# A change to a kernel

A Trainium2 kernel in raw Bass. Each change is traced through the code before it is run; then its result is given, and at the end why.

## The inputs

From the reference program:

~~~python
D_MODEL = 1024
BATCH = 1
SEQ = 512
DEPTH = 1
HEAD_DIM = 64
N_ATT_HEADS = 12
ATT_WIDTH = N_ATT_HEADS * HEAD_DIM
DILATED_PATTERNS = ((128, 1), (512, 4), (2048, 16))
ATT_BLOCK = 128
SSM_EXPAND = 2
SSM_INNER = SSM_EXPAND * D_MODEL
SSM_HEAD_DIM = 64
SSM_HEADS = SSM_INNER // SSM_HEAD_DIM
SSM_GROUPS = 8
SSM_STATE = 128
SSM_CONV = 4
SSM_CHUNK = 128
CONV_DIM = SSM_INNER + 2 * SSM_GROUPS * SSM_STATE
FFN_HIDDEN = 4 * D_MODEL
N_BRANCHES = 2
IN_SPLITS = (ATT_WIDTH, ATT_WIDTH, ATT_WIDTH, SSM_INNER, CONV_DIM, SSM_HEADS, N_BRANCHES * D_MODEL)
IN_PROJ_WIDTH = sum(IN_SPLITS)
RMS_EPS = 1e-6
D_MIX = D_MODEL
D_CONV = D_MIX // 2
D_RET = D_MIX - D_CONV
N_RET_HEADS = 4
RET_HEAD_DIM = D_RET // N_RET_HEADS
CONV_WIDTH = 31
CHUNK = 128
D_FF = ((8 * D_MODEL // 3 + 255) // 256) * 256
D_PLE = 256
ROPE_BASE = 10000.0
EPS = 1e-6
D_IN = 2 * D_CONV + 4 * D_RET
_drawn_inputs = setup_inputs
def setup_inputs(seed=0):
    out = dict(first_inputs(seed))
    for name, value in second_inputs(seed + 1).items():
        if name != "x":
            out[name + "_2"] = value
    return out
def setup_inputs(seed=0):
    import zlib
    import numpy as np
    out = dict(_drawn_inputs(seed))
    spreads = {}
    factors = {'b_gate': 8.0,
     'mix_pre_norm_2': 6.559,
     'conv_dw_b_2': 22.25,
     'conv_ln_w_2': 46.185,
     'conv_ln_b_2': 46.036,
     'mix_post_norm_2': 33.197,
     'ffn_pre_norm_2': 41.984,
     'ffn_post_norm_2': 174.815,
     'ple_post_norm_2': 200.0}
    for name, (base, spread) in spreads.items():
        noise = np.random.default_rng([zlib.crc32(name.encode()), seed]).standard_normal(out[name].shape)
        drawn = base * np.exp(spread * noise) if base else spread * noise
        out[name] = __import__('jax').numpy.asarray(drawn.astype(out[name].dtype))
    for name, factor in factors.items():
        out[name] = (out[name] * factor).astype(out[name].dtype)
    return out
~~~

## The kernel

This version passes the check below. Parts that the changes do not touch are left out, as marked.

~~~python
from collections import namedtuple
import numpy as np
import concourse.bass as bass
from concourse import mybir
F32 = mybir.dt.float32
F32R = mybir.dt.float32r
ALU = mybir.AluOpType
ACT = mybir.ActivationFunctionType
P = 128
T = 512
D = 1024
C8 = D // P
# ... lines 13 to 19 left out
S_HEADS, GROUPS, S_INNER, S_STATE = 32, 8, 2048, 128
# ... lines 21 to 39 left out
for _c in range(C8):
    MIX_ORDER += [("sp", _c)] + ([("gs", _c + 2)] if _c + 2 < C8 else [])
# ... lines 42 to 44 left out
for _n, _job in enumerate(MIX_ORDER):
    JOBS[_job] = Job(_u, {"ap": PAIRS, "sp": 2 * TILES}.get(_job[0], TILES), _n % 2, _outs[_n % 2])
    _outs[_n % 2] += 1
    _u += 2 if _job[0] == "sp" else 1
# ... lines 49 to 67 left out
ROW_AT = {n: (8, 12, 48) if n == ROW["ln"] else (0, 4, 40) for n in ROW.values()}
# ... lines 69 to 84 left out
for _name, (_t, _n, _p, _q, _) in PHASES.items():
# ... lines 86 to 94 left out
VEC = {}
_at = 0
for _name, _n in (("pre1", 8), ("post1", 8), ("fpre1", 8), ("fpost1", 8), ("gate_b", 16), ("ssm_norm", 16),
# ... lines 98 to 101 left out
    VEC[_name] = _at
    _at += _n
NVEC = _at
STATS = {}
_q, _k = 0, 0
for _name, _n, _squares in (("pre1", 1, 8), ("post1", 2, 9), ("fpre1", 0, 8), ("fpost1", 2, 9),
# ... lines 108 to 111 left out
SUMMED = {"pre1": 0, "fpre1": 1, "pre2": 2, "fpre2": 3, "fpost2": 4}
# ... lines 113 to 118 left out
class Turn:
    def __init__(self, name, i=0, first=0):
        _, self.slots, *self.outs, self.ends = PHASES[name]
# ... lines 122 to 140 left out
def block_program(nc, weights, x, p, vectors, constants, att_tables, ret_tables, acs_dram, out):
# ... lines 142 to 165 left out
    tiny = place("tiny", [P, 64])
    diag = place("diag", [P, T])
    sq = place("sq", [P, 2, T])
    pre1_w = place("pre1_w", [P, C8])
# ... lines 170 to 173 left out
    K = 1024
# ... lines 175 to 191 left out
    acs_h = place("acs_h", [S_HEADS, T], at=g_at + 12 * K)
# ... lines 193 to 196 left out
    k_t = [place(f"k_t{n}", [P, T], at=g_at + (24 + 2 * n) * K) for n in range(2)]
# ... lines 198 to 241 left out
    ps = [nc.alloc_psum_tensor(f"bank{i}", [P, T], F32) for i in range(8)]
# ... lines 243 to 252 left out
    x_landed = [sem(f"x_landed{c}") for c in range(C8 // 2)]
# ... lines 254 to 256 left out
    sq_ready, sq_used = sem("sq_ready"), sem("sq_used")
    var_ready, sd_ready = sem("var_ready"), sem("sd_ready")
    factor_ready, rb_ready = sem("factor_ready"), sem("rb_ready")
    n_ready, u_hi_ready, u_ready = sem("n_ready"), sem("u_hi_ready"), sem("u_ready")
    x_ready = sem("x_ready")
    def v(name, k=0, n=1):
        return vec[:, VEC[name] + k:VEC[name] + k + n]
    def chunk(a, c):
        return a(c) if callable(a) else a[:, c, :]
    def x_lo_chunk(c):
        return x_lo[c // 4][:, c % 4, :]
    def mix_lo_chunk(c):
        return mix_lo[c // 4][:, c % 4, :]
    def freed(engine, turn, bank, m):
        engine.wait_ge(out_free[bank], turn.out(bank, m) + 2)
    def ended(engine, turn, j):
        if j < 0:
            engine.wait_ge(out_ready[0], turn.out(0, 0))
            engine.wait_ge(out_ready[1], turn.out(1, 0))
        elif turn.ends[j]:
            bank, m = turn.ends[j]
            engine.wait_ge(out_ready[bank], turn.out(bank, m) + 1)
        else:
            engine.wait_ge(slot_inside, turn.i * 8 + (j - j // 3 + 1))
    def first_bank(i, j):
        return {2: THIRD, 3: FOURTH}.get(j, j % 2) if isinstance(i, int) and i == 0 else j % 2
    block = nc.Block()
    with block:
        @block.sync
        def _(sp):
            stream = weights[0:SLOTS // RING * RING].rearrange("(g r) p n -> g r p n", r=RING)
            def tokens(c):
# ... lines 289 to 295 stand in the diff
            first_slot(1)
            tokens(4)
            tokens(6)
            first_slot(2)
            sp.dma_start(cst[:], constants).then_inc(sem("const_landed"), 16)
            first_slot(3)
            sp.dma_start(vec[:], vectors).then_inc(sem("const_landed"), 16)
            sp.wait_ge(sem("const_landed"), 32)
            sp.dma_start(dist[:], att_tables).then_inc(sem("const_landed"), 16)
            with sp.Fori(1, SLOTS // RING) as g:
                for s in range(RING):
                    sp.wait_ge(lo_done, g * RING + (s + 1 - RING))
                    sp.dma_start(raw[:, s, :], stream[g, s]).then_inc(landed[s], 16)
            for u in range(SLOTS // RING * RING, SLOTS):
                sp.wait_ge(lo_done, u + 1 - RING)
                sp.dma_start(raw[:, u % RING, :], weights[u]).then_inc(landed[u % RING], 16)
            for c in range(C8):
                sp.wait_ge(sem("odd_result_ready" if c % 2 else "result_ready"), c // 2 + 1)
                sp.dma_start(out[:, c, HALF[0]], xs[:, c, HALF[0]]).then_inc(sem("stored"), 16)
            for c in range(0, C8, 2):
                sp.wait_ge(sem("result_ready"), (C8 + c) // 2 + 1)
                sp.dma_start(out[:, c, HALF[1]], xs[:, c, HALF[1]]).then_inc(sem("stored"), 16)
            sp.wait_ge(sem("stored"), 16 * 2 * C8)
        @block.gpsimd
        def _(pool):
            def low_half(slot, n):
                w = slice(n * TILES * P // 2, (n + 1) * TILES * P // 2)
                return nc.gpsimd.tensor_tensor(w_lo[:, slot, w], raw[:, slot, w], w_hi[:, slot, w].bitcast(F32),
                                               ALU.subtract)
            def low_halves(u):
                pool.wait_ge(hi_done, u + 1)
# ... lines 327 to 379 left out
        def _(pe):
            mm = nc.tensor.matmul
            def exact(dst, slot, tile, hi, lo, first, last):
                w = slice(tile * P, tile * P + P)
                mm(dst, w_hi[:, slot, w], hi, start=first, stop=False)
                mm(dst, w_hi[:, slot, w], lo, start=False, stop=False)
                return mm(dst, w_lo[:, slot, w], hi, start=False, stop=last)
# ... lines 387 to 397 left out
            def half_unit(name, slot, c, h, hi, lo):
# ... lines 399 to 404 left out
                elif c > WHOLE:
                    last.then_inc(sem("half_ready"), 1)
            def half_sum(name, h):
                q, _ = STATS[name]
                pe.wait_ge(sq_ready, q + WHOLE + 2 * h + 2)
                parts = [diag[:, HALF[h]], sq[:, 1, HALF[0]], sq[:, 1, HALF[1]], sq[:, 0, HALF[0]]]
# ... lines 411 to 413 left out
                for t in range(2):
                    for n, part in enumerate(parts):
                        last = mm(ms[:, 2 * h + t:2 * h + t + 1], part[:, t * P:(t + 1) * P], ones[:, 0:1],
                                  start=(n == 0), stop=(n == len(parts) - 1))
                last.then_inc(sq_used, 1 + h)
            def half_spread(name, h):
                _, k = STATS[name]
# ... lines 421 to 460 left out
                    pe.wait_ge(out_free[j], turn.out(j, 0) + 1)
                for c in range(TILES):
                    pe.wait_ge(ready, ready0 + c + 1)
                    for j in range(2):
                        last_mm = exact(ps[j][:], turn.slot(j), c, chunk(hi, c), chunk(lo, c), c == 0, c == TILES - 1)
                        if c == TILES - 1:
                            last_mm.then_inc(out_ready[j], 1)
            def wide_sum(name):
                pe.wait_ge(sem("wide_total"), WIDE[name] + 1)
                for t in range(QB):
                    last = mm(ms[:, t:t + 1], diag[:, t * P:(t + 1) * P], ones[:, 0:1], start=True, stop=True)
                last.then_inc(sem("summed"), 1)
            def keep_clock(n, bank=4, cols=T):
                for _ in range(n):
                    mm(ps[bank][:, 0:cols], ones, cst[:, 0:cols], start=True, stop=True)
            def stat_sum(q_end):
                pe.wait_ge(sq_used, q_end)
                for t in range(QB):
                    last = mm(ms[:, t:t + 1], diag[:, t * P:(t + 1) * P], ones[:, 0:1], start=True, stop=True)
                last.then_inc(sem("summed"), 1)
            def stat_broadcast(k):
                pe.wait_ge(factor_ready, k + 1)
                for t in range(QB):
                    last = nc.tensor.transpose(rb[:, t * P:(t + 1) * P], tiny[:, 40 + t:41 + t].broadcast_to([P, P]), ident)
                last.then_inc(rb_ready, 1)
            def raw_tile(name, t, bank=None):
                job = JOBS[name]
                last = exact(ps[job.bank if bank is None else bank][:], job.unit % RING, t, x_hi[:, t, :], x_lo_chunk(t),
                             t == 0, t == TILES - 1)
                if t == TILES - 1:
# ... lines 491 to 496 stand in the diff
                    pe.wait_ge(lo_done, 2)
                elif t < TILES // 2:
                    pe.wait_ge(sem("slot0_half"), 2)
                else:
                    pe.wait_ge(lo_done, 1)
                raw_tile((part, 0), t)
            def first_values():
                pe.wait_ge(lo_done, JOBS["v", 0].unit + 1)
                for t in range(TILES):
                    if t == 2:
                        pe.wait_ge(sem("const_landed"), 32)
                        stat_sum(STATS["pre1"][0] + C8)
                    if t == 5:
                        stat_broadcast(STATS["pre1"][1])
                    raw_tile(("v", 0), t, 7)
            def job_tiles(name, t0, t1):
                job = JOBS[name]
                for t in range(t0, t1):
                    u = job.unit + t // TILES
                    if t % TILES == 0:
                        pe.wait_ge(lo_done, u + 1)
                    if t == 0:
                        pe.wait_ge(out_free[job.bank], job.m + 1)
                    if name in RAW_JOBS:
                        raw_tile(name, t)
                        continue
                    if name == ("v", 1):
                        pe.wait_ge(u_ready, t + 1)
                    if name[0] == "ap":
                        hi, lo = att_hi, att_lo
                        if name[1] == 0:
                            pe.wait_ge(sem("att_split"), t + 1)
                    elif name[0] == "sp":
# ... lines 530 to 537 left out
                    elif t % TILES == TILES - 1:
# ... lines 539 to 543 left out
            def scores(step):
# ... lines 545 to 549 left out
                for h in range(2):
                    rows = slice(h * HEAD, h * HEAD + HEAD)
                    mm(ps[2 + 2 * (step % 2) + h][:, 0:n], q_t[i % 2][rows, s * P:(s + 1) * P], k_t[i % 2][rows, 0:n],
# ... lines 553 to 561 left out
            def attended(step):
# ... lines 563 to 567 left out
                for kb in range(s + 1):
                    for h in range(2):
                        last = mm(ps[7][h * HEAD:(h + 1) * HEAD, s * P:(s + 1) * P],
# ... lines 571 to 582 left out
            def dt_turn():
                evicted(("dt", 0))
                for t in range(QB):
                    last = nc.tensor.transpose(ps[7][:, t * S_HEADS:(t + 1) * S_HEADS], acs_h[:, t * P:(t + 1) * P],
                                               ident[0:S_HEADS, 0:S_HEADS])
                last.then_inc(sem("dt_logits"), 1)
            def decay_sums():
# ... lines 590 to 592 left out
                mm(ps[6][:, 0:P], tri, hd[:, 4, :], start=True, stop=True)
                mm(ps[6][:, P:2 * P], ones, hd[:, 4, :], start=True, stop=True).then_inc(sem("acs_sum"), 1)
# ... lines 595 to 637 left out
            def ssm_group(g, between):
# ... lines 639 to 652 left out
                for t in range(QB):
                    w = slice(t * P, (t + 1) * P)
                    last = mm(ps[5][:, w], post[:, now + 2, w], post[:, now + 3, w], start=True, stop=True)
# ... lines 656 to 661 left out
                for c in range(3):
                    last = mm(ps[2 + c // 2][:, c % 2 * 256:c % 2 * 256 + 256], b_tok[:, c, :], xw[:, c, :],
# ... lines 664 to 666 left out
                for pair in range(2):
# ... lines 668 to 674 left out
                    for c in range(QB):
                        w = slice(c * P, (c + 1) * P)
                        for h in heads:
                            last = mm(ps[6 + pair][h % 2 * HEAD:h % 2 * HEAD + HEAD, w], xd[:, c, h * HEAD:(h + 1) * HEAD],
                                      decay[:, h, w], start=True, stop=(c == 0))
                        if c:
                            for h in heads:
                                last = mm(ps[6 + pair][h % 2 * HEAD:h % 2 * HEAD + HEAD, w],
# ... lines 683 to 687 left out
                for t in range(QB):
                    last = nc.tensor.transpose(ps[7][:, t * P:(t + 1) * P], diag[:, t * P:(t + 1) * P], ident)
# ... lines 690 to 703 left out
            for c in range(C8):
                whole(("sp", c))
# ... lines 706 to 709 left out
            def outputs(name, count, hi, lo, ready, ready0=0):
                for i in range(2):
                    turn = Turn(name, i)
                    for j in range(4):
# ... lines 714 to 716 left out
                        elif 1 < c < count:
# ... lines 718 to 747 left out
            def ret_scores(h):
# ... lines 749 to 751 left out
                for kb in (0, 1, 3, 2):
                    mm(ps[R_BANK[kb]][:, R_OFF[kb]:R_OFF[kb] + T - kb * P], rot_k[:, kb * P:(kb + 1) * P],
# ... lines 754 to 761 left out
            def ret_values(h):
                pe.wait_ge(sem("r_vtok_ready"), h + 1)
                pe.wait_ge(sem("decayed"), 4 * h + 4)
                for kb in range(QB):
                    n = T - kb * P
                    last = mm(ps[7][:, kb * P:T], r_vtok[:, kb, :], r_s[:, S_OFF[kb]:S_OFF[kb] + n],
                              start=(kb == 0), stop=(kb == QB - 1), skip_group_check=True)
                last.then_inc(sem("retained"), 1)
            def ret_sum(h):
                pe.wait_ge(sem("ret_squared"), h + 1)
                for t in range(QB):
                    last = mm(ps[6][:, t:t + 1], sq[:, 0, t * P:(t + 1) * P], ones[:, 0:1], start=True, stop=True)
# ... lines 774 to 782 left out
            def conv_mean(c0, c1):
                for c in range(c0, c1):
                    pe.wait_ge(sem("conv_done"), max(c + 1, 3))
                    last = mm(ps[2][:], ones, cv[:, c, :], start=(c == 0), stop=(c == 3))
                if c1 == 4:
                    last.then_inc(sem("mean_sum"), 1)
            def conv_squares(c0, c1):
                pe.wait_ge(sem("centred"), 4)
                for c in range(c0, c1):
                    pe.wait_ge(sem("centred_squared"), c + 1)
                    for t in range(QB):
                        last = mm(ps[2][:, t:t + 1], ln_t[:, c, t * P:(t + 1) * P], ones[:, 0:1],
# ... lines 795 to 879 left out
            for n in range(C8):
                if n == 1:
                    stat_sum(q + C8)
                elif n == 3:
# ... lines 884 to 901 left out
        def _(act):
# ... lines 903 to 917 left out
            def square(q, c, src, wait_all=False):
                if not isinstance(q, int) or q >= 2:
                    act.wait_ge(sq_used, q if wait_all or c == 0 else q - 1)
                return af(sq[:, c % 2, :], src, ACT.Square).then_inc(sq_ready, 1)
# ... lines 922 to 924 left out
            def round_u(n0):
                for c in range(C8):
                    act.wait_ge(n_ready, n0 + c + 1)
                    af(u_hi[:, c, :], sq[:, c % 2, :], ACT.Copy).then_inc(u_hi_ready, 1)
# ... lines 929 to 933 left out
            def square_two(name, h, src):
                n = STATS[name][0] + WHOLE + 2 * h
                act.wait_ge(sq_used, n - 1)
                af(sq[:, 1, :].rearrange("p (a n) -> p a n", a=2), src, ACT.Square).then_inc(sq_ready, 1)
            def square_one(name, h, src):
                n = STATS[name][0] + WHOLE + 2 * h + 1
                act.wait_ge(sq_used, n - 1)
                af(sq[:, 0, 0:H], src, ACT.Square).then_inc(sq_ready, 1)
            def two_ready(name, h):
                if h:
                    bank, count, _ = tail_counts(name)[6]
                    act.wait_ge(out_ready[bank], count)
                else:
                    act.wait_ge(sem("half_ready"), 2 * HALVED[name] + 1)
            def one_ready(name, h):
                if h:
                    bank, count, _ = tail_counts(name)[7]
                    act.wait_ge(out_ready[bank], count)
                else:
                    act.wait_ge(sem("half_ready"), 2 * HALVED[name] + 2)
            def copy_two(name, h):
                bank = tail_counts(name)[5 + h][0]
                af(y_u[:, WHOLE:C8 - 1, HALF[h]], two_tail[h], ACT.Copy).then_inc(out_free[bank], 1)
            def copy_one(name, h):
                free = out_free[tail_counts(name)[7][0]] if h else sem("half_copied")
                af(y_u[:, C8 - 1, HALF[h]], one_tail[h], ACT.Copy).then_inc(free, 1)
            def outputs(name, stat):
                q, _ = STATS[stat]
                for c in range(WHOLE):
                    turn, j = Turn(name, c // 4), c % 4
                    ahead(turn, j)
                    ready(turn, j % 2, j // 2)
                    square(q + c, c, ps[j % 2][:])
                    af(y_u[:, c, :], ps[j % 2][:], ACT.Copy).then_inc(out_free[j % 2], 1)
            def raw_high(c):
                act.wait_ge(x_landed[c // 2], 16 if c >= 2 else 32)
                af(x_hi[:, c, :], xs[:, c, :], ACT.Identity, scale=pre1_w[:, c:c + 1]).then_inc(sem("x_hi_done"), 1)
            def first_square(c):
                if c >= 2:
                    act.wait_ge(sq_used, c - 1)
                af(ps[4 + c % 2][:], xs[:, c, :], ACT.Square).then_inc(sq_ready, 1)
# ... lines 975 to 980 stand in the diff
            raw_high(0)
            raw_high(1)
            act.wait_ge(landed[0], 16)
            middle = TILES * P // 2
            af(w_hi[:, 0, 0:middle], raw[:, 0, 0:middle], ACT.Copy).then_inc(sem("slot0_half"), 1)
            af(w_hi[:, 0, middle:], raw[:, 0, middle:], ACT.Copy).then_inc(hi_done, 1)
            raw_high(2)
            raw_high(3)
            split(1, 1)
            for c in range(4, C8):
                raw_high(c)
            split(2, 2)
            for c in range(3):
                first_square(c)
            split(3, 3)
            for c in range(3, C8):
                first_square(c)
            stat_root(0)
            def evict(name, dst, **how):
                job = JOBS[name]
                act.wait_ge(out_ready[job.bank], job.m + 1)
                af(dst, ps[job.bank][0:dst.shape[0], :], ACT.Copy, **how).then_inc(out_free[job.bank], 1)
            def refill(name):
                job = JOBS[name]
                act.wait_ge(out_ready[job.bank], job.m + 1)
                split(job.unit + RING, job.unit % RING)
            def k_in(i):
                if i >= 2:
                    act.wait_ge(sem("scores_ready"), 8 * (i - 1))
                evict(("k", i), k_t[i % 2][:])
                refill(("k", i))
            def q_in(i):
                evict(("q", i), q_t[i % 2][:], scale=-float(HEAD) ** -0.5)
                refill(("q", i))
            def v_in(i):
# ... lines 1016 to 1018 left out
                refill(("v", i))
            def exponentials(step):
                n = (step % QB + 1) * P
                for h in range(2):
                    block, b = 2 * (step % 2) + h, (2 * step + h) % 8
                    act.wait_ge(sem("logits_done"), 2 * step + h + 1)
                    af(logits[:, block, 0:n], logits[:, block, 0:n], ACT.Exp, scale=-1.0,
                       bias=tiny[:, 8 + b:9 + b], accum_out=tiny[:, 16 + b:17 + b]).then_inc(sem("exp_done"), 1)
# ... lines 1027 to 1035 left out
            def first_tap(g, j):
# ... lines 1037 to 1044 left out
                at = VEC["conv4"] + (4 * g + j) * (CONV4 + 1)
                af(post[:, 4 * (g % 2) + j, :], ps[job.bank][:], ACT.Identity, scale=vec[:, at + CONV4 - 1:at + CONV4],
                   bias=vec[:, at + CONV4:at + CONV4 + 1]).then_inc(sem("first_tap"), 1)
                refill(group_jobs(g)[j])
# ... lines 1049 to 1053 left out
            def z_tanh(g, j):
                job = JOBS[group_jobs(g)[4 + j]]
                act.wait_ge(out_ready[job.bank], job.m + 1)
                if g >= 2:
                    act.wait_ge(sem("y_gated"), 2 * (g - 2) + j + 1)
                af(zz[:, 2 * (g % 2) + j, :], ps[job.bank][:], ACT.Tanh, scale=0.5).then_inc(sem("z_tanh"), 1)
                refill(group_jobs(g)[4 + j])
            acs_rows = acs_dram.rearrange("(g a h) t -> g a h t", a=2, h=2)
            def load_decays(g, a):
                if g:
                    act.wait_ge(sem("y_done"), 2 * (g - 1) + a + 1)
                act.dma_start(bc[:, 2 * a:2 * a + 2, :], acs_rows[g, a].partition_broadcast(P))\
                    .then_inc(sem(f"bc_landed{a}"), 16)
            def decays(g, a):
                act.wait_ge(sem(f"bc_landed{a}"), 16 * (g + 1))
                af(tiny[:, 24 + 8 * a:32 + 8 * a].rearrange("p (h c) -> p h c", h=2), bc[:, 2 * a:2 * a + 2, P - 1:T:P],
                   ACT.Exp).then_inc(sem("ends_done"), 1)
                heads = (2 * a, 2 * a + 1)
                for h in heads:
                    for c in range(QB):
                        w = slice(c * P, (c + 1) * P)
                        last = af(decay[:, h, w], bc[:, h, w], ACT.Relu, scale=-1.0,
                                  bias=heads_t[:, 1, c, g * HPG + h:g * HPG + h + 1])
                    last.then_inc(sem("decay_gap"), 1)
                for h in heads:
                    act.wait_ge(sem("decay_gap"), g * 4 + h + 1)
                    af(decay[:, h, :], decay[:, h, :], ACT.Exp, scale=-1.0).then_inc(sem("decay_exp"), 1)
                act.wait_ge(sem("ends_done"), 2 * g + a + 1)
                for h in heads:
                    af(bc[:, h, :], bc[:, h, :], ACT.Exp).then_inc(sem("bc_exp"), 1)
            refill(("k", 0))
# ... lines 1085 to 1107 stand in the diff
                    if s == 1:
                        q_in(i + 1)
                    if s == 3:
                        v_in(i + 1)
                elif s < 2:
                    first_tap(0, 2 * s)
                    first_tap(0, 2 * s + 1)
                else:
                    z_tanh(0, s - 2)
                if s == 3:
                    act.wait_ge(sem("attended"), step + 1)
                    af(att_hi[:, i, :], ps[7][:], ACT.Copy).then_inc(sem("att_hi"), 1)
                if step == 2:
                    act.wait_ge(sem("dt_abs"), 1)
                    af(hd[:, 4, :], hd[:, 3, :], ACT.Exp, scale=-1.0).then_inc(sem("dt_exp"), 1)
# ... lines 1123 to 1128 stand in the diff
                    act.wait_ge(sem("acs_ready"), 1)
                    act.dma_start(acs_dram, acs_h[:]).then_inc(sem("acs_stored"), 16)
                if step == 7:
                    af(hd[:, 5, :], hd[:, 5, :], ACT.Exp).then_inc(sem("dt_exp"), 1)
                if step == 12:
                    act.wait_ge(sem("acs_stored"), 16)
                    act.wait_ge(sem("heads_ready"), 1)
                    load_decays(0, 0)
                    load_decays(0, 1)
                if step == 20:
                    decays(0, 0)
                if step == 21:
                    tanh_conv(0, 0)
                    tanh_conv(0, 1)
                if step == 22:
                    tanh_conv(0, 2)
                    decays(0, 1)
            tanh_conv(0, 3)
            def b_tokens(g):
                act.wait_ge(sem("b_turned"), g + 1)
                af(b_tok[:].rearrange("p c n -> p (c n)"), ps[4][:], ACT.Copy).then_inc(sem("b_tok_ready"), 1)
            def first_state(g):
                act.wait_ge(sem("state_sums"), g + 1)
                af(states[:, 0, :], ps[2][:, 0:256], ACT.Copy).then_inc(sem("state0"), 1)
            def y_square(g, j):
                act.wait_ge(sem("y_gated"), g * 2 + j + 1)
                if g:
                    act.wait_ge(sem("ssm_squares"), g)
                af(sq[:, j, :], y_g[:, j, :], ACT.Square).then_inc(sem("y_squared"), 1)
            def ssm_root(g):
                act.wait_ge(sem("ssm_var"), g + 1)
                af(tiny[:, 4:8], tiny[:, 0:4], ACT.Sqrt).then_inc(sem("ssm_sd"), 1)
            def att_output(c):
                evict(("ap", c), att_acc[:, c, :])
                refill(("ap", c))
# ... lines 1164 to 1191 left out
            def gate_a(c):
# ... lines 1193 to 1200 left out
                refill(("ga", c))
            def gate_s(c):
# ... lines 1203 to 1206 left out
                af(sq[:, c % 2, :], ps[job.bank][:], ACT.Tanh, scale=0.5, bias=half[:, C8 + c:C8 + c + 1])\
                    .then_inc(out_free[job.bank], 1)
                refill(("gs", c))
# ... lines 1210 to 1236 left out
            for c in range(C8):
                job = JOBS["sp", c]
# ... lines 1239 to 1244 left out
                af(mix_hi[:, c, :], sq[:, c % 2, :], ACT.Copy).then_inc(sem("mixed_hi"), 1)
# ... lines 1246 to 1325 left out
            q, _ = STATS["fpost1"]
# ... lines 1327 to 1353 left out
            refill(("a", 0))
            glu_value(0)
            refill(("b", 0))
            glu_value(1)
            refill(("a", 1))
            stat_root(STATS["pre2"][1])
            def conv_weight(c, t):
                at = VEC["conv31"] + c * (CONV31 + 1) + t
# ... lines 1362 to 1373 left out
            def head_in(part, h, dst):
# ... lines 1375 to 1379 left out
                refill((part, h))
# ... lines 1381 to 1396 left out
            def ret_square(h):
# ... lines 1398 to 1402 left out
                af(sq[:, 0, :], ps[7][:], ACT.Square).then_inc(sem("ret_squared"), 1)
            def row_root(n):
                act.wait_ge(sem("row_var"), n + 1)
                var, sd, _ = ROW_AT[n]
# ... lines 1407 to 1413 left out
            refill(("b", 1))
            glu_tanh(1)
            refill(("a", 2))
            conv_seed(1)
            refill(("b", 2))
            glu_value(3)
            refill(("a", 3))
            glu_tanh(2)
            refill(("b", 3))
            glu_tanh(3)
            for h in range(R_HEADS):
# ... lines 1425 to 1441 left out
                if h < 3:
                    refill(("g2", h))
# ... lines 1444 to 1452 left out
            refill(("g2", last_head))
# ... lines 1454 to 1479 left out
            q, _ = STATS["post2"]
            for c in range(WHOLE):
                job = JOBS["out2", c]
                act.wait_ge(out_ready[job.bank], job.m + 1)
                refill(("out2", c))
# ... lines 1485 to 1493 left out
            refill(("out2", 5))
            half_root("post2", 0)
            refill(("out2", 6))
# ... lines 1497 to 1502 left out
            def gated_high(i):
                turn = Turn("swiglu", i)
                for n in range(2):
                    ahead(turn, 2 * n)
                    freed(act, turn, 0, n)
                    af(sq[:, 1, :], sq[:, 0, :], ACT.Tanh, scale=0.5).then_inc(sem("gate2_tanh"), 1)
# ... lines 1509 to 1511 left out
            def opening_high(n):
# ... lines 1513 to 1516 left out
                af(sq[:, 1, :], sq[:, 0, :], ACT.Tanh, scale=0.5).then_inc(sem("gate2_tanh"), 1)
# ... lines 1518 to 1557 left out
            q, _ = STATS["ple"]
# ... lines 1559 to 1595 left out
        def _(dve):
# ... lines 1597 to 1599 left out
            def sum_squares(q, c):
# ... lines 1601 to 1603 left out
                if c == 1:
                    tt(diag[:], sq[:, 0, :], sq[:, 1, :], ALU.add).then_inc(sq_used, 2)
                else:
                    dve.wait_ge(sq_used, q + c)
                    tt(diag[:], diag[:], sq[:, c % 2, :], ALU.add).then_inc(sq_used, 1)
# ... lines 1609 to 1626 left out
            def stat(name, eps=EPS, input_var=None):
                _, k = STATS[name]
# ... lines 1629 to 1631 left out
            def u_scaled(c):
                if c >= 2:
                    dve.wait_ge(u_ready, c - 1)
                stt(out=sq[:, c % 2, :], in0=xs[:, c, :], scalar=v("pre1", c), in1=x_factor[:], op0=ALU.mult,
                    op1=ALU.mult).then_inc(n_ready, 1)
            def u_rest(c):
                dve.wait_ge(u_hi_ready, c + 1)
                tt(u_lo[:, c, :], sq[:, c % 2, :], u_hi[:, c, :].bitcast(F32), ALU.subtract).then_inc(u_ready, 1)
            def raw_rest(c):
                dve.wait_ge(sem("x_hi_done"), c + 1)
                stt(out=x_lo_chunk(c), in0=xs[:, c, :], scalar=pre1_w[:, c:c + 1], in1=x_hi[:, c, :].bitcast(F32),
# ... lines 1643 to 1646 left out
            def first_sum(c):
                dve.wait_ge(sq_ready, c + 1)
                if c == 0:
                    nc.vector.tensor_copy(diag[:], ps[4][:]).then_inc(sq_used, 1)
                else:
                    dve.wait_ge(sq_used, c)
                    tt(diag[:], diag[:], ps[4 + c % 2][:], ALU.add).then_inc(sq_used, 1)
            def factored(name, dst, scale=None):
                job = JOBS[name]
                src = ps[7 if name == ("v", 0) else job.bank][0:dst.shape[0], :]
                dve.wait_ge(out_ready[job.bank], job.m + 1)
                rows = x_factor[0:dst.shape[0], :]
                if scale is None:
                    tt(dst, src, rows, ALU.mult).then_inc(out_free[job.bank], 1)
                else:
                    stt(out=dst, in0=src, scalar=scale, in1=rows, op0=ALU.mult, op1=ALU.mult)\
                        .then_inc(out_free[job.bank], 1)
# ... lines 1664 to 1687 left out
            def add_half(h):
                dve.drain()
                tt(diag[:, HALF[h]], diag[:, HALF[h]], sq[:, 1, HALF[0]], ALU.add)
                dve.drain()
                return tt(diag[:, HALF[h]], diag[:, HALF[h]], sq[:, 1, HALF[1]], ALU.add)
            def halved_norm(name, y, scale, n0, eps=EPS, input_var=None, evict=None):
# ... lines 1694 to 1705 left out
                if evict is None:
                    for bank, _, free in counts[3:6]:
# ... lines 1708 to 1711 left out
                def scaled(i):
# ... lines 1713 to 1717 left out
                    elif i == C8:
                        if evict is None:
                            for bank, _, free in counts[6:8]:
                                dve.wait_ge(out_free[bank], free)
                        dve.wait_ge(rb_ready, k + 2)
                    stt(out=y[:, c, HALF[h]], in0=y[:, c, HALF[h]], scalar=v(name, c), in1=rb_half[h],
                        op0=ALU.mult, op1=ALU.mult).then_inc(sem("y_scaled"), 1)
                def added(i):
                    h, c = divmod(i, C8)
                    dve.wait_ge(sem("y_scaled"), first + i + 1)
                    tt(xs[:, c, HALF[h]], xs[:, c, HALF[h]], y[:, c, HALF[h]], ALU.add).then_inc(x_ready, 1)
                def rest(i):
                    h, c = divmod(i, C8)
                    dve.wait_ge(u_hi_ready, n0 + i + 1)
                    stt(out=u_lo[:, c, HALF[h]], in0=xs[:, c, HALF[h]], scalar=v(scale, c),
                        in1=u_hi[:, c, HALF[h]].bitcast(F32), op0=ALU.mult, op1=ALU.subtract).then_inc(u_ready, 1)
                scaled(0)
                for i in range(C8):
                    scaled(i + 1)
                    added(i)
                    if i:
                        rest(i - 1)
                    if evict and i == 2:
                        evict(7)
                    if i == 4:
                        half_var(name, 1, eps, input_var)
                    if i == 5:
                        half_factor(name, 1)
                for c in range(C8):
                    i = C8 + c
                    scaled(i + 1)
                    added(i)
# ... lines 1750 to 1755 stand in the diff
            dve.wait_ge(sem("slot0_half"), 1)
            first_low(0, 0).then_inc(sem("slot0_half"), 1)
            raw_rest(1)
            dve.wait_ge(hi_done, 1)
            first_low(0, 1).then_inc(lo_done, 1)
            raw_rest(2)
            raw_rest(3)
            dve.wait_ge(hi_done, 2)
            first_low(1, 0)
            first_low(1, 1).then_inc(lo_done, 1)
            for c in range(4, C8):
                raw_rest(c)
            for c in range(C8 - 2):
                first_sum(c)
            dve.wait_ge(sem("const_landed"), 32)
            ts(half[:, 0:16], v("gate_b", 0, 16), 0.5, None, ALU.mult)
            ts(half[:, 16:32], v("d_skip", 0, 16), 0.5, None, ALU.mult)
            for c in range(C8 - 2, C8):
                first_sum(c)
            for landed_x in x_landed[1:]:
                dve.wait_ge(landed_x, 16)
            def by_chunk(row):
                return row.unsqueeze(1).broadcast_to([P, QB, S_HEADS])
            def heads(k):
                return hd[:, k, :].rearrange("p (c h) -> p c h", c=QB)
            def biases(i):
                for h in range(2):
                    stt(out=bias[:, h, :], in0=dist[:, 0:T], scalar=slopes[:, 2 * i + h:2 * i + h + 1],
                        in1=dist[:, T:2 * T], op0=ALU.mult, op1=ALU.add)
                dve.drain()
# ... lines 1786 to 1814 left out
            def dt_logits():
                dve.wait_ge(sem("dt_logits"), 1)
                tt(heads(0), ps[7][:, 0:P].rearrange("p (c h) -> p c h", c=QB), by_chunk(v("dt_bias", 0, S_HEADS)),
                   ALU.add).then_inc(sem("dt_read"), 1)
# ... lines 1819 to 1853 left out
                    .then_inc(sem("dt_to_end"), 1)
            def weights_to_end():
                dve.wait_ge(sem("dt_exp"), 3)
                tt(heads_t[:, 2, :, :], heads(5), heads_t[:, 0, :, :], ALU.mult).then_inc(sem("heads_ready"), 1)
                dve.drain()
            def silu(g, j):
                dve.wait_ge(sem("tanh_done"), g * 4 + j + 1)
                now = 4 * (g % 2) + j
                stt(out=post[:, now, :], in0=th[:, j % 2, :], scalar=1.0, in1=post[:, now, :],
                    op0=ALU.add, op1=ALU.mult).then_inc(sem("silu_done"), 1)
            def conv4(g, j):
                job, now = JOBS[group_jobs(g)[j]], 4 * (g % 2) + j
                at = VEC["conv4"] + (4 * g + j) * (CONV4 + 1)
                dve.wait_ge(sem("first_tap"), g * 4 + j + 1)
                for back in range(1, CONV4):
                    tap = at + CONV4 - 1 - back
                    if back > 1:
                        dve.drain()
                    last = stt(out=post[:, now, back:T], in0=ps[job.bank][:, 0:T - back], scalar=vec[:, tap:tap + 1],
                               in1=post[:, now, back:T], op0=ALU.mult, op1=ALU.add)
                last.then_inc(out_free[job.bank], 1)
                dve.drain()
                nc.vector.memset(tiny[:, 61:62], 0.0).then_inc(sem("conv4_done"), 1)
            def z_silu(g, j):
                job, now = JOBS[group_jobs(g)[4 + j]], 2 * (g % 2) + j
                dve.wait_ge(sem("z_tanh"), g * 2 + j + 1)
                stt(out=zz[:, now, :], in0=zz[:, now, :], scalar=1.0, in1=ps[job.bank][:], op0=ALU.add, op1=ALU.mult)\
                    .then_inc(out_free[job.bank], 1)
            dve.wait_ge(sem("const_landed"), 48)
            biases(0)
            stat("pre1")
# ... lines 1885 to 1920 stand in the diff
                    conv4(0, 0)
                if step == 21:
                    conv4(0, 2)
                if s == 2 and i + 1 < PAIRS:
                    biases(i + 1)
                if step + 2 < QB * PAIRS:
                    logit(step + 2)
                if step == 20:
                    conv4(0, 1)
                if step == 21:
                    conv4(0, 3)
                if s == 3:
                    att_rest(i)
                if step == 1:
# ... lines 1935 to 1940 stand in the diff
                    dt_series((15, 13, 11, 9))
                if step == 5:
                    dt_series((7, 5, 3))
                    dt_done()
                if step == 6:
                    decay_tokens()
                if step == 8:
                    weights_to_end()
                if step == 21:
                    silu(0, 0)
                    silu(0, 1)
                if step == 22:
                    silu(0, 2)
                    z_silu(0, 0)
                if step == 23:
                    z_silu(0, 1)
                    silu(0, 3)
            def group_inputs(g):
                def per_head(n, j):
                    return heads_t[:, n, :, g * HPG + 2 * j:g * HPG + 2 * j + 2].unsqueeze(3).broadcast_to([P, QB, 2, HEAD])
                for j in range(2):
                    dve.wait_ge(sem("x_turned"), g * 2 + j + 1)
                    src = ps[2 + j][:].rearrange("p (c h f) -> p c h f", c=QB, h=2)
                    cols = slice(j * P, (j + 1) * P)
                    tt(xw[:, :, cols].rearrange("p c (h f) -> p c h f", h=2), src, per_head(2, j), ALU.mult)
                    tt(xd[:, :, cols].rearrange("p c (h f) -> p c h f", h=2), src, per_head(0, j), ALU.mult)\
                        .then_inc(sem("xw_ready"), 1)
                dve.wait_ge(sem("bc_product"), g + 1)
                tt(gm[:], ps[5][:].rearrange("p (c t) -> p c t", c=QB), tri.unsqueeze(1).broadcast_to([P, QB, P]),
                   ALU.mult)
# ... lines 1971 to 1997 left out
            def y_sum(g):
                dve.wait_ge(sem("y_squared"), 2 * g + 2)
                tt(diag[:], sq[:, 0, :], sq[:, 1, :], ALU.add).then_inc(sem("ssm_squares"), 1)
# ... lines 2001 to 2080 left out
            def mix(c):
                dve.wait_ge(out_free[JOBS["gs", c].bank], JOBS["gs", c].m + 2)
                job = JOBS["sp", c]
                dve.wait_ge(out_ready[job.bank], job.m + 1)
                stt(out=sq[:, c % 2, :], in0=sq[:, c % 2, :], scalar=1.0, in1=ps[job.bank][:], op0=ALU.add, op1=ALU.mult)\
                    .then_inc(out_free[job.bank], 1)
                dve.drain()
                tt(sq[:, c % 2, :], sq[:, c % 2, :], att_acc[:, c, :], ALU.add).then_inc(sem("mixed"), 1)
                dve.wait_ge(sem("mixed_hi"), c + 1)
                tt(mix_lo_chunk(c), sq[:, c % 2, :], mix_hi[:, c, :].bitcast(F32), ALU.subtract)\
# ... lines 2091 to 2094 left out
            def keep_scale(name, dst):
# ... lines 2096 to 2100 left out
                for c in range(4, C8):
                    dve.wait_ge(sem("wide_squared"), n + c + 1)
                    dve.wait_ge(sem("wide_added"), WIDE[name] * 6 + c - 3)
                    to = sq[:, 0, :] if c == C8 - 1 else parts[c % 2]
                    tt(to, parts[c % 2], wide[:, c, :], ALU.add).then_inc(sem("wide_added"), 1)
                dve.wait_ge(sem("wide_added"), WIDE[name] * 6 + 6)
                tt(diag[:], parts[0], sq[:, 0, :], ALU.add).then_inc(sem("wide_total"), 1)
# ... lines 2108 to 2144 left out
            def tail_evict(n):
# ... lines 2146 to 2148 left out
                bank, count, _ = tail_counts("fpost1")[n]
# ... lines 2150 to 2154 left out
                elif n == 6:
# ... lines 2156 to 2182 left out
            def taps(first, end):
                for n in range(first, end):
# ... lines 2185 to 2189 left out
                    at = VEC["conv31"] + c * (CONV31 + 1) + t
# ... lines 2191 to 2328 left out
            def silu_gate(k):
                dve.wait_ge(sem("gate2_tanh"), k + 1)
                stt(out=sq[:, 1, :], in0=sq[:, 1, :], scalar=1.0, in1=sq[:, 0, :], op0=ALU.add, op1=ALU.mult)
                dve.drain()
            def hidden(k):
                dve.drain()
                stt(out=h_tmp[:], in0=sq[:, 1, :], scalar=0.5, in1=h_scale[:], op0=ALU.mult, op1=ALU.mult)\
# ... lines 2336 to 2340 left out
            def opening_gated(k):
# ... lines 2342 to 2344 left out
                scaled = tt(sq[:, 0, :], ps[gate][:], h_scale[:], ALU.mult)
# ... lines 2346 to 2351 left out
                product = tt(sq[:, 1, :], sq[:, 1, :], ps[up][:], ALU.mult)
# ... lines 2353 to 2355 left out
            def gated(i, n):
                turn = Turn("swiglu", i)
                ready(turn, 0, n)
                tt(sq[:, 0, :], ps[0][:], h_scale[:], ALU.mult).then_inc(out_free[0], 1)
                silu_gate(i * 2 + n)
                ready(turn, 1, n)
                tt(sq[:, 1, :], sq[:, 1, :], ps[1][:], ALU.mult).then_inc(out_free[1], 1)
# ... lines 2363 to 2436 left out
def weight_stream(w):
# ... lines 2438 to 2461 left out
    for part, i in MIX_ORDER:
        if part in starts:
            columns(w_in, starts[part] + i * P)
        elif part == "dt":
            columns(w_in, dt0, width=S_HEADS)
        elif part == "ap":
            att_out(i)
        elif part == "sp":
# ... lines 2470 to 2481 left out
    for part, i in MIX2_ORDER:
        if part == "out2":
            columns(w_out2, i * P)
        elif part in "ab":
# ... lines 2486 to 2501 left out
def feature_vectors(w):
    vec = np.zeros((P, NVEC), np.float32)
    def put(name, a, at=0):
        a = a.reshape(-1, P).T
        vec[:, VEC[name] + at:VEC[name] + at + a.shape[1]] = a
    for name, key in (("pre1", "norm_mix_pre_w"), ("post1", "norm_mix_post_w"), ("fpre1", "norm_ffn_pre_w"),
# ... lines 2508 to 2514 left out
    for g in range(GROUPS):
        for j, c in enumerate((2 * g, 2 * g + 1, 16 + g, 24 + g)):
            vec[:, VEC["conv4"] + (4 * g + j) * 5:VEC["conv4"] + (4 * g + j + 1) * 5] = taps[:, c * P:(c + 1) * P].T
    taps = np.concatenate([w["conv_dw_w_2"][0], w["conv_dw_b_2"]])
    for c in range(4):
        vec[:, VEC["conv31"] + c * 32:VEC["conv31"] + (c + 1) * 32] = taps[:, c * P:(c + 1) * P].T
    for name in ("dt_bias", "a_log"):
        vec[:, VEC[name]:VEC[name] + S_HEADS] = w[name]
# ... lines 2523 to 2550 left out
def kernel(**inputs):
# ... lines 2552 to 2558 left out
    arrays = {
        "weights": stream, "x": by_feature(w["x"][0]), "p": by_feature(w["p_2"][0, 0]),
        "vectors": feature_vectors(w), "constants": cst, "att_tables": att_tables, "ret_tables": ret_tables,
# ... lines 2562 to 2570 left out
~~~

## The check

Each version is built for the chip and then run in the instruction-level simulator with its race detector on. The run must end, and the outputs must be finite and agree with the reference within bounds. A version can fail by a data race, a semaphore race, a deadlock, NaN or inf, wrong values, a read of memory that it has not written, or a refusal by the build. The simulator fills memory that was never written with NaN and refuses most reads of bytes that still belong to an earlier tile.

## Change 1, to the kernel above

~~~diff
--- before.py
+++ after.py
@@ -289,7 +289,6 @@
                 sp.dma_start(xs[:, c:c + 2, :], x[:, c:c + 2, :]).then_inc(x_landed[c // 2], 16)
             def first_slot(s):
                 sp.dma_start(raw[:, s, :], stream[0, s]).then_inc(landed[s], 16)
-            sp.dma_start(pre1_w[:], vectors[:, VEC["pre1"]:VEC["pre1"] + C8]).then_inc(x_landed[0], 16)
             tokens(0)
             first_slot(0)
             tokens(2)
@@ -491,6 +490,8 @@
                     last.then_inc(out_ready[job.bank], 1)
             for j in range(2):
                 pe.wait_ge(out_free[j], 1)
+            for _ in range(8):
+                mm(ps[6][:], diag[:, 0:P], diag[:], start=True, stop=True)
             for part, t in OPENING:
                 pe.wait_ge(sem("x_split"), t + 1)
                 if part == "q":
@@ -975,6 +976,7 @@
             def round_u(c):
                 act.wait_ge(n_ready, c + 1)
                 af(u_hi[:, c, :], sq[:, c % 2, :], ACT.Copy).then_inc(u_hi_ready, 1)
+            act.dma_start(pre1_w[:], vectors[:, VEC["pre1"]:VEC["pre1"] + C8]).then_inc(x_landed[0], 16)
             act.wait_ge(out_free[0], 1)
             load_root_table()
             act.wait_ge(x_landed[0], 32)
@@ -1085,23 +1087,24 @@
             act.wait_ge(rb_ready, 1)
             af(x_factor[:], rb[:], ACT.Copy).then_inc(sem("factor_kept"), 1)
             refill(("q", 0))
+            af(tiny[:, 62:63], tiny[:, 63:64], ACT.Exp)
+            exponentials(0)
+            exponentials(1)
+            refill(("v", 0))
             round_u(0)
             round_u(1)
-            refill(("v", 0))
-            exponentials(0)
-            round_u(2)
-            exponentials(1)
-            for c in range(3, 6):
-                round_u(c)
             refill(("dt", 0))
             for step in range(QB * PAIRS):
                 i, s = divmod(step, QB)
                 p_copy(step)
                 if step == 0:
+                    round_u(2)
+                    round_u(3)
+                    refill(("k", 1))
+                elif step == 1:
+                    round_u(5)
                     round_u(6)
-                    round_u(7)
-                if step < 2:
-                    refill((("k", 1), ("q", 1))[step])
+                    refill(("q", 1))
                 elif i < PAIRS - 1:
                     if s == 0:
                         k_in(i + 1)
@@ -1123,6 +1126,8 @@
                     af(hd[:, 7, 0:S_HEADS], v("a_log", 0, S_HEADS), ACT.Exp).then_inc(sem("dt_exp"), 1)
                 if step + 2 < QB * PAIRS:
                     exponentials(step + 2)
+                if step < 2:
+                    round_u((4, 7)[step])
                 if step == 7:
                     act.wait_ge(sem("acs_turned"), 1)
                     af(acs_h[:], ps[6][0:S_HEADS, :], ACT.Copy).then_inc(sem("acs_ready"), 1)
@@ -1750,6 +1755,7 @@
                     rest(i - 1)
                 rest(2 * C8 - 1)
             nc.vector.memset(tiny[:], 0.0).then_inc(out_free[0], 1)
+            nc.vector.memset(diag[:], 0.0)
             nc.vector.memset(half[:], 0.0).then_inc(out_free[1], 1)
             dve.wait_ge(x_landed[0], 32)
             raw_rest(0)
@@ -1885,36 +1891,32 @@
             dve.wait_ge(sem("factor_kept"), 1)
             factored(("k", 0), k_t[0][:])
             factored(("q", 0), q_t[0][:], -float(HEAD) ** -0.5)
-            u_scaled(0)
-            u_scaled(1)
-            u_rest(0)
             factored(("v", 0), v_t[:])
             logit(0)
             logit(1)
-            u_scaled(2)
-            u_rest(1)
+            u_scaled(0)
             normal(0)
-            u_scaled(3)
-            u_rest(2)
             normal(1)
-            u_scaled(4)
-            u_rest(3)
-            u_scaled(5)
-            u_rest(4)
-            factored(("dt", 0), acs_h[:])
+            u_scaled(1)
+            u_rest(0)
             for step in range(QB * PAIRS):
                 i, s = divmod(step, QB)
+                if step == 0:
+                    factored(("dt", 0), acs_h[:])
                 if s == 0:
                     v_tokens(i)
                 if step == 0:
+                    u_scaled(2)
+                    u_rest(1)
+                    dt_logits()
+                    u_scaled(3)
+                    u_rest(2)
+                if step == 1:
+                    factored(("k", 1), k_t[1][:])
+                    u_scaled(5)
+                    u_rest(4)
                     u_scaled(6)
                     u_rest(5)
-                    dt_logits()
-                    u_scaled(7)
-                    u_rest(6)
-                    u_rest(7)
-                if step == 1:
-                    factored(("k", 1), k_t[1][:])
                 if step == 2:
                     factored(("q", 1), q_t[1][:], -float(HEAD) ** -0.5)
                 if step == 20:
@@ -1935,6 +1937,13 @@
                     dt_parts()
                 if step + 2 < QB * PAIRS:
                     normal(step + 2)
+                if step == 0:
+                    u_scaled(4)
+                    u_rest(3)
+                if step == 1:
+                    u_scaled(7)
+                    u_rest(6)
+                    u_rest(7)
                 if step == 3:
                     dt_ratio()
                 if step == 4:
~~~

### Trace

1. The diff in order.
 - sync: the `pre1_w` load (16 onto `x_landed[0]`) leaves the SP queue.
 - tensor: eight `mm(ps[6][:], diag[:, 0:P], diag[:], ...)` are added after the waits for `out_free[0]` and `out_free[1]`; they touch `diag` and bank 6 and have no increment.
 - scalar: the `pre1_w` load is issued here. A one-column `Exp` reads `tiny` column 63 and writes column 62. `exponentials(0)`, `exponentials(1)` and `refill(("v", 0))` go ahead of `round_u(0)`. The later `round_u` calls spread over steps 0 and 1.
 - vector: `memset(diag[:], 0.0)` is added between the `tiny` and `half` memsets. `u_scaled`, `u_rest`, `factored(("dt", 0))` and `dt_logits` are rearranged (`sq`, `n_ready`, `u_ready`, `acs_h`).

2. `pre1_w` move. `x_landed[0]` still receives 16 from `tokens(0)` and 16 from `pre1_w`. The readers are `act.wait_ge(x_landed[0], 32)`, `dve.wait_ge(x_landed[0], 32)` and `raw_high` with 32 for c below 2. No printed wait asks for 16 on semaphore 0. The Trainium skill on DMA warns that two DMAs sharing one semaphore blur intermediate values, but 32 is the full sum of both. The queue they came from does not matter, so this closes.

3. First bytes of `diag` for the new matmuls. The vector order is `memset(tiny).then_inc(out_free[0], 1)`, `memset(diag)`, `memset(half).then_inc(out_free[1], 1)`. PE waits for 1 on both. The Vector queue is strict FIFO, and the kernel already signals through the last of a pair, as in `first_low(1, 0)` then `first_low(1, 1).then_inc(lo_done, 1)`. The increment of `half` therefore covers the `diag` memset. The zeros exist before PE reads them, and NaN is not in question.

4. Operand legality. `ps[6][:]` is [128, 512] F32, one 2 KiB bank. The stationary is [128, 128] and the moving operand [128, 512]. `diag` is already a matmul operand in `stat_sum`. `start=True, stop=True` each time overwrites finite zeros. Later PE writes to bank 6 follow in PE order. This is legal.

5. Who overwrites `diag` after those eight reads? The first later writer is `first_sum(0)`: `dve.wait_ge(sq_ready, c + 1)` with c = 0, then `tensor_copy(diag[:], ps[4][:]).then_inc(sq_used, 1)`. Is there an edge from the PE matmuls to this copy? The matmuls raise nothing. The next PE instructions wait for `x_split`, `slot0_half` and `lo_done`. The first printed PE increment in the opening is `last.then_inc(out_ready[job.bank], 1)` at t = 7 of a job.

6. The other end of that question. Vector before `first_sum(0)` waits for `x_landed[0]` at 32, `slot0_half` at 1 (scalar), `hi_done` at 1 and 2 (scalar), and `x_hi_done` through `raw_rest` (scalar). Then `sq_ready` at 1 comes from scalar's `first_square(0)`, which for c = 0 has no wait. Scalar before it waits for `out_free[0]` (vector), `x_landed` and `landed[0]` (DMA), and runs `split(1, 1)` and `split(2, 2)` on ring slots in their first use. The SP loads of slots 0 to 3 use no wait. None of these sources is PE. Part of `first_low`, `raw_rest` and the definition of `split` is left out; nothing printed suggests a PE wait, since w_hi slots 0 to 2 have no earlier matmul reader.

7. Could PE's own waits order it indirectly? PE waits on vector, not the other way: `stat_sum` waits for `sq_used` at q + 8, which orders reads after writes. It says nothing about the warm-up reads against `first_sum(0)`. The Trainium skill's overview says engines run in parallel unless a semaphore stands between them, and that unsynchronised access to the same memory is a hazard. The warm-up read of `diag` and the write by `first_sum(0)` are therefore unordered. In the version before, the first PE reader of `diag` was `stat_sum`, after all eight sums, so this exposure is new. Time may separate them in practice, but time is no edge.

8. The `u` chain, run by hand. Vector order: scaled 0, 1, rest 0; step 0: scaled 2, rest 1, scaled 3, rest 2, then after `normal(2)` scaled 4, rest 3; step 1: scaled 5, rest 4, scaled 6, rest 5, then scaled 7, rest 6, rest 7. `u_scaled(c)` waits for `u_ready` c - 1: c = 2 needs 1 (rest 0 done), c = 4 needs 3 (rest 2 done), c = 7 needs 6 (rest 5 done). The two `sq` slots are never overwritten early.

9. Scalar's side: round 0, 1; step 0: 2, 3, then 4 after `exponentials(2)`; step 1: 5, 6, then 7 after `exponentials(3)`. `round_u(4)` needs scaled 4, which vector issues after `normal(2)`, which needs `exponentials(2)`, already issued. `u_rest(2)` needs `round_u(2)`, which comes after `p_copy(0)` and that after `normal(0)`, already past on vector. `round_u(7)` and scaled 7 pair likewise after exponentials 3. No cycle appears between the two. PE's placement of `("v", 1)`, which waits for `u_ready` up to 8, against `scores(3)` is left out; no verdict rests on it.

10. The `Exp` on `tiny` column 63: the memset of `tiny` is covered by scalar's `act.wait_ge(out_free[0], 1)`. Column 62 has no printed reader; vector uses 61. `factored(("dt", 0), acs_h[:])` still precedes `dt_logits()`, which waits for PE's `dt_turn`. Both close.

11. Weighing. The counts and slots of the reordered chain hold where printed. The fault met first is early: the warm-up matmuls read `diag` with no completion signal, and `first_sum(0)` overwrites it with no wait that reaches back to PE. Values would be harmless, since bank 6 results are discarded, but a race detector judges order, not use. The forecast is a data race on `diag`; the residual doubt lies in left-out lines of `split` and `first_low`.

Verdict before the run: it fails with a data race (chance of passing: 14 in 100).

### Result

The version failed with a data race.

~~~text
RaceCondition: Single-core race (core 0)
WRITE(diag_62) without proper synchronization with prior op READ(diag_62) which is PE instruction #8, but this WRITE is only synchronized with PE instructions through #0.
Prior Instruction I-440 :  PE Matmult out=[dt.float32@bank6_set:[[512, 128], [1, 512]]] in=[dt.float32@diag_62_set:[[512, 128], [1, 512]], dt.float32@diag_62_set:[[512, 128], [1, 128]]] start_tensor_calc=True stop_tensor_calc=True tile_size=(128, 128) tile_position=(0, 0) 
Current Instruction I-11269 : DVE TensorCopy wait:S[sq_ready]>=1 out=[dt.float32@diag_62_set:[[512, 128], [1, 512]]] in=[dt.float32@bank4_set:[[512, 128], [1, 512]]]  update:S[sq_used]++1
~~~

## Trying a fix

Step 7 found this: the DVE TensorCopy is `first_sum(0)` writing `diag`, PE instruction #8 a warm-up matmul reading it. `sq_ready` at 1 reaches PE only through #0. The edge must come from an existing semaphore, since the build has none left; `slot0_half` runs PE to vector before the copy.

~~~diff
--- before.py
+++ after.py
@@ -492,5 +492,6 @@
                 pe.wait_ge(out_free[j], 1)
             for _ in range(8):
-                mm(ps[6][:], diag[:, 0:P], diag[:], start=True, stop=True)
+                warm = mm(ps[6][:], diag[:, 0:P], diag[:], start=True, stop=True)
+            warm.then_inc(sem("slot0_half"), 1)
             for part, t in OPENING:
                 pe.wait_ge(sem("x_split"), t + 1)
@@ -498,5 +499,5 @@
                     pe.wait_ge(lo_done, 2)
                 elif t < TILES // 2:
-                    pe.wait_ge(sem("slot0_half"), 2)
+                    pe.wait_ge(sem("slot0_half"), 3)
                 else:
                     pe.wait_ge(lo_done, 1)
@@ -1760,5 +1761,5 @@
             dve.wait_ge(x_landed[0], 32)
             raw_rest(0)
-            dve.wait_ge(sem("slot0_half"), 1)
+            dve.wait_ge(sem("slot0_half"), 2)
             first_low(0, 0).then_inc(sem("slot0_half"), 1)
             raw_rest(1)
~~~

Vector's wait for 2 counts scalar's half and the eighth matmul, which completes last; `first_sum(0)` follows it. Vector's own increment comes after that wait and makes 3, which PE awaits. The warm-up matmuls need only `out_free` counts raised earlier, so no cycle forms. Risks are a left-out waiter on `slot0_half` and a hidden fault in PE's placement of `("v", 1)` against `scores(3)`. Both look less likely than a clean run. Chance of passing: 80 in 100.

The patched version passed the check.

The run confirms that the added edge removes the race on `diag`, and that no fault hid behind it, `("v", 1)` against `scores(3)` included; the patched version was not run on a chip. It orders more than needed: `first_low(0, 0)` and the vector work behind it now wait for the warm-up, where a wait just before `first_sum(0)` would do. "The build has none left" and "must" rest on nothing printed. In the printed code only scalar and vector raised `slot0_half` before the patch; it runs from PE to vector only by the increment that the patch adds.

## Why change 1 failed

The deciding rule is the one in the Trainium skill's overview: engines synchronize only through semaphores; the message shows that for this pair the write is synchronized with PE only through #0. Before the change, the first printed PE reader of `diag` was `stat_sum`, after all eight sums, so the opening sums needed no edge from PE. On a chip the printed code suggests no harm: a late read alters only bank 6, whose warm-up product nothing printed reads, and `diag` keeps the copied value. Not run on a chip.

The trace in hindsight. Steps 5 to 7 decided it and hold. The recount of `u_ready` in step 8 holds: c = 2, 4 and 7 need 1, 3 and 6, met by rests 0, 2 and 5. Step 6 rested partly on the left-out bodies of `split` and `first_low`; "through #0" settles that no edge from the warm-up matmuls hides there. Step 9 leaned on the unprinted bodies of `p_copy` and `normal`, and left `("v", 1)` open; the patched version keeps that reordered chain, so the simulator found no deadlock in it. Step 3's zero fill before an increment on the next memset also stands in the patched version.

To carry over. When warm-up matmuls read a borrowed buffer, find the next writer of that buffer on another engine and follow its waits back to a PE increment carried by the last of those matmuls or by a later PE matmul, transpose or drain; ordering the fill before the read is only half.
